# A change to a kernel

A Trainium2 kernel in raw Bass. Each change is traced through the code before it is run; then its result is given, and at the end why.

## The inputs

From the reference program:

~~~python
D_MODEL = 1024
BATCH = 1
SEQ = 1024
DEPTH = 1
N_HEADS = 8
HEAD_DIM = 64
N_KV_HEADS = 2
GROUP = N_HEADS // N_KV_HEADS
ATTN_WIDTH = N_HEADS * HEAD_DIM
KV_WIDTH = 2 * N_KV_HEADS * HEAD_DIM
N_NSA_BRANCHES = 3
CMP_BLOCK = 32
CMP_STRIDE = 16
CMP_HIDDEN = 64
SEL_BLOCK = 64
SEL_TOP_N = 16
WINDOW = 512
Q_BLOCK = 128
POOL_GROUPS = 4
POOL_GROUP_DIM = 128
POOL_WIDTH = POOL_GROUPS * POOL_GROUP_DIM
POOL_WINDOWS = (2, 4, 8, 16)
N_MIXERS = 2
D_FF = 4 * D_MODEL
IN_WIDTH = ATTN_WIDTH + N_NSA_BRANCHES * KV_WIDTH + N_NSA_BRANCHES * N_HEADS + POOL_WIDTH + N_MIXERS * D_MODEL
EPS = 1e-6
NEG = -1e30
FORCE = 1e6
kernel_name = "nsa_pool_gated_hybrid"
_drawn_inputs = setup_inputs
def setup_inputs(seed: int = 0) -> dict:
    key = jax.random.key(seed)
    ks = jax.random.split(key, 16)
    def nrm(k, shape, fan_in):
        return jax.random.normal(k, shape, jnp.float32) * (fan_in ** -0.5)
    def gain(k, shape):
        return 1.0 + 0.02 * jax.random.normal(k, shape, jnp.float32)
    return {
        "x": jax.random.normal(ks[0], (BATCH, SEQ, D_MODEL), jnp.float32),
        "norm1_g": gain(ks[1], (DEPTH, D_MODEL)),
        "w_in": nrm(ks[2], (DEPTH, D_MODEL, IN_WIDTH), D_MODEL),
        "cmp_pe": 0.02 * jax.random.normal(ks[3], (DEPTH, 2, CMP_BLOCK, HEAD_DIM), jnp.float32),
        "cmp_w1": nrm(ks[4], (DEPTH, 2, CMP_BLOCK, HEAD_DIM, CMP_HIDDEN), CMP_BLOCK * HEAD_DIM),
        "cmp_w2": nrm(ks[5], (DEPTH, 2, CMP_HIDDEN, HEAD_DIM), CMP_HIDDEN),
        "w_attn_proj": nrm(ks[6], (DEPTH, ATTN_WIDTH, D_MODEL), ATTN_WIDTH),
        "w_pool": nrm(ks[7], (DEPTH, POOL_GROUPS, POOL_GROUP_DIM, POOL_GROUP_DIM), POOL_GROUP_DIM),
        "pool_scale": gain(ks[8], (DEPTH, POOL_WIDTH)),
        "w_pool_proj": nrm(ks[9], (DEPTH, POOL_WIDTH, D_MODEL), POOL_WIDTH),
        "w_out": nrm(ks[10], (DEPTH, D_MODEL, D_MODEL), D_MODEL),
        "norm2_g": gain(ks[11], (DEPTH, D_MODEL)),
        "w_ff1": nrm(ks[12], (DEPTH, D_MODEL, D_FF), D_MODEL),
        "w_ff2": nrm(ks[13], (DEPTH, D_FF, D_MODEL), D_FF),
        "final_g": gain(ks[14], (D_MODEL,)),
    }
def setup_inputs(seed=0):
    import zlib
    import numpy as np
    out = dict(_drawn_inputs(seed))
    spreads = {}
    factors = {'norm1_g': 4.742,
     'cmp_pe': 200.0,
     'pool_scale': 18.338,
     'norm2_g': 13.312,
     'final_g': 23.653}
    for name, (base, spread) in spreads.items():
        noise = np.random.default_rng([zlib.crc32(name.encode()), seed]).standard_normal(out[name].shape)
        drawn = base * np.exp(spread * noise) if base else spread * noise
        out[name] = __import__('jax').numpy.asarray(drawn.astype(out[name].dtype))
    for name, factor in factors.items():
        out[name] = (out[name] * factor).astype(out[name].dtype)
    return out
~~~

## The kernel

This version passes the check below. Parts that the changes do not touch are left out, as marked.

~~~python
import concourse.bass as bass
from concourse import mybir
from contextlib import ExitStack
def hybrid_trunk(nc, x, norm1_g, w_in, cmp_pe, cmp_w1, cmp_w2, w_attn_proj, w_pool, pool_scale,
                 w_pool_proj, w_out, norm2_g, w_ff1, w_ff2, final_g, out):
    f32 = mybir.dt.float32
    f32r = mybir.dt.float32r
    ALU = mybir.AluOpType
    ACT = mybir.ActivationFunctionType
    P = 128
    S, D = x.shape[1], x.shape[2]
    KT = D // P
    TT = S // P
    HALF = 512
    FF = w_ff1.shape[2]
    HEADS, HD, GROUPS = 8, 64, 2
    GR = HEADS // GROUPS
# ... lines 18 to 29 left out
    U_POOL, U_GATE, U_KC, U_VC, U_KS, U_VS, U_KW, U_VW, U_Q = 0, 4, 5, 6, 7, 8, 9, 10, 11
# ... lines 31 to 35 left out
    HK = KT // 2
    PAIRS = FF // (2 * P)
    RP = 2
    ROUNDS = PAIRS // RP
    I_B11, I_B21, I_T2, I_T1, I_T3, I_B22, I_T4, N_PROD = 0, 1, 2, 3, 4, 5, 6, 7
    QUADS = KT // 4
# ... lines 42 to 46 left out
    HALVES = 2 * KT
# ... lines 48 to 57 left out
    with ctx:
        def sem(name):
            return ctx.enter_context(nc.semaphore(name))
# ... lines 61 to 73 left out
        ident = place("ident", [P, P])
        ones = place("ones", [P, P])
        gcol = place("gcol", [P, GAINS])
        g2, psc, gf = gcol[:, 0:KT], gcol[:, KT:KT + 4], gcol[:, KT + 4:]
        qscale = place("qscale", [P, N1])
        ssum = place("ssum", [P, TT])
        msq = place("msq", [P, TT])
# ... lines 81 to 175 left out
        TAIL = cursor[0]
# ... lines 177 to 187 left out
        TILE = HALF * 4
# ... lines 189 to 210 left out
        sums = [[at(f"csum{b}_{e}", [P, HALF], left[b] if e == 0 else spare[b]) for e in range(2)] for b in range(4)]
# ... lines 212 to 232 left out
        ost = at("ost", [P, 4, D], TAIL)
        sqs = at("sqs", [P, 2, HALF], TAIL + 8 * TILE)
        sqf = at("sqf", [P, 2, HALF], TAIL + 10 * TILE)
        cursor[0] = ARENA + 32768
        xF = place("xF", [P, KT, S])
        psU = ctx.enter_context(nc.psum_tensor("psU", [P, 4, HALF], f32))
        psX = ctx.enter_context(nc.psum_tensor("psX", [P, 4, HALF], f32))
        psS0 = psU[:, 0:2, :].rearrange("p b n -> p (b n)")
        psS1 = psU[:, 2:4, :].rearrange("p b n -> p (b n)")
        proj = nc.dram_tensor("proj_scratch", [N1 * P, S], f32).ap()
# ... lines 243 to 249 left out
        u_done = sem("u_done")
# ... lines 251 to 279 left out
        res = [sem("res0"), sem("res1")]
        pre_ready, op_raw, op_hi, op_lo = sem("pre_ready"), sem("op_raw"), sem("op_hi"), sem("op_lo")
        up_in, dn_in = [sem(f"up_in{c}") for c in range(4)], [sem(f"dn_in{c}") for c in range(4)]
        t_ready, copied, summed = sem("t_ready"), sem("copied"), sem("summed")
        sq_ready = sem("sq_ready")
        sq_sum, ms_done, root2, inv_ready = sem("sq_sum"), sem("ms_done"), sem("root2"), sem("inv_ready")
        relued, squared, hid_hi, hid_lo, hid_sum = sem("relued"), sem("squared"), sem("hid_hi"), sem("hid_lo"), sem("hid_sum")
        st_res, ld_res = sem("st_res"), [sem(f"ld_res{c}") for c in range(4)]
        added = [[sem(f"added{b}_{e}") for e in range(2)] for b in range(4)]
        fin_sq, fin_x, fin_add = sem("fin_sq"), sem("fin_x"), sem("fin_add")
        fin_ss, fin_rms, fin_r, fin_t = sem("fin_ss"), sem("fin_rms"), sem("fin_r"), sem("fin_t")
        fin_o = [sem("fin_oV"), sem("fin_oA")]
        st_out = [sem(f"st_out{c}") for c in range(4)]
        def raw_need(n):
            twice = [c for c in range(N3, N4 + 1) if c <= n and c % 2 == n % 2]
            return 16 * (n // 2 + 1) + 16 * len(twice)
        def proj_col(n):
            return O_POOL + P * n if n < U_GATE else O_GATE if n == U_GATE else O_GATE - 6 * P + P * (n - U_KC) if n < U_Q \
                else P * (n - U_Q)
        first_block = [0]
# ... lines 300 to 320 left out
        g1b = psU[:, 2:4]
# ... lines 322 to 325 left out
        def up_done(p, i):
            return 2 * N5 + DONE_ROUND * (p // RP) + N_PROD * (p % RP) + i + 1
# ... lines 328 to 340 left out
        def item_done(g):
            r, c = divmod(g, ITEMS)
            k, i = divmod(c, N_PROD)
            return up_done(RP * r + k, i) if k < RP else down_done(r, k - RP, i, 1)
# ... lines 345 to 352 left out
        HID_AT = {I_T2: 0, I_T3: 1, I_B22: 2, I_T4: 3}
        HID_NAME = ("A11", "A22", "A12", "S1")
        HID_LO = ("A11", "A22", "A12", "S2", "S1", "S3", "S4")
        def tokens(c):
            return slice(HALF, 2 * HALF) if c in (1, 3) else slice(0, HALF)
# ... lines 358 to 361 left out
        HI_ORDER = [(name, j) for j in range(HK) for name in ("A11", "S3")] + \
                   [(name, j) for j in range(HK) for name in ("A12", "A22", "S1", "S2", "S4")]
        LO_ORDER = [(name, j) for j in range(HK) for name in ("A11", "S3")] + \
                   [(name, j) for j in range(HK) for name in ("A12", "S2", "S1", "S4", "A22")]
        RAW_ORDER = [("S3", j) for j in range(HK)] + [(name, j) for j in range(HK) for name in ("S1", "S2", "S4")]
        PRODUCTS = (("A11", "X"), ("A12", "Z"), ("S2", "X"), ("S1", "Y"), ("S3", "X"), ("S4", "Y"), ("A22", "X"))
        def up_bank(p, which):
            q = p % RP
            return {"X": psU[:, 2 * (p // RP % 2) + q], "Y": psX[:, q], "Z": psX[:, 2 + q]}[which]
        def down_bank(r, d, which, e):
            return {"X": psU[:, 2 * ((r + 1 + d) % 2) + e], "Y": psX[:, e], "Z": psX[:, 2 + e]}[which]
        def down_place(d, c, e):
            m = 4 * d + 2 * (c in (1, 2)) + e
# ... lines 375 to 380 stand in the diff
        def turn_bank(t, q):
            return psX[:, 2 * (t % 2) + q]
        block = ctx.enter_context(nc.Block())
        @block.sync
        def _(sp):
            def load(n, src, slot):
                sp.wait_ge(w_hi, n - 1)
                sp.wait_ge(w_lo, n - 1)
                sp.dma_start(wraw[:, slot], src).then_inc(w_raw[slot], 16)
# ... lines 390 to 396 left out
            for lo, src in ((0, norm2_g[0]), (KT, pool_scale[0]), (KT + 4, final_g)):
                gain_rows = src.rearrange("(k p) -> k p", p=P)
# ... lines 399 to 405 left out
            def load_unit(n):
                if n < N1:
                    load(n, w_in_u[:, :, bass.ds(proj_col(n), P)], n % 2)
                elif n < N3:
# ... lines 410 to 423 left out
            def load_shifted(dst, unit, s):
                src = rows(unit).rearrange("(g d) t -> d g t", d=HD)
                sp.dma_start(dst[0:HD], src).then_inc(s, 16)
                sp.dma_start(dst[HD:P, :, 0:S - 1], src[:, :, 1:S]).then_inc(s, 16)
            def load_twice(dst, unit, s):
                src = rows(unit).rearrange("(g d) t -> d g t", d=HD)
                for side in range(2):
                    sp.dma_start(dst[side * HD:(side + 1) * HD], src).then_inc(s, 16)
            def load_q(it):
# ... lines 433 to 435 left out
                src = proj[U_Q * P + g * GR * HD:U_Q * P + (g + 1) * GR * HD, i * P:(i + 1) * P]
# ... lines 437 to 538 left out
            def store_res(m):
                for h in range(2):
                    cols = slice(h * HALF, (h + 1) * HALF)
                    sp.wait_ge(res[h], m + 1)
                    sp.dma_start(resid[m * P:(m + 1) * P, cols], xT[:, m, cols]).then_inc(st_res, 16)
# ... lines 544 to 546 left out
            def load_set(n, c):
                r, k = divmod(n, SETS)
                p, d = RP * r + k, k - RP
                half, side = divmod(c, 2)
                if k < RP:
                    src = w_ff1_u[:, HK * half:HK * (half + 1), (2 * p + side) * P:(2 * p + side + 1) * P]
                    dst = raw[c][:]
                else:
                    src = w_ff2_u[:, HK * r + half:HK * (r + 1):2, 4 * P * d + 2 * P * side:4 * P * d + 2 * P * (side + 1)]
                    dst = raw[c][:].rearrange("p (q e) n -> p q (e n)", q=RP)
                sp.dma_start(dst, src).then_inc(up_in[c], 16)
            def load_down(m, split):
                sp.wait_ge(w_lo, split)
                sp.dma_start(raw_dn[m % 4][:], w_ff2_u[:, HK * (ROUNDS - 1):HK * ROUNDS, m * P:(m + 1) * P]).then_inc(dn_in[m % 4], 16)
            N_SETS = SETS * (ROUNDS - 1) + RP
# ... lines 562 to 566 left out
            for n in range(1, N_SETS):
                past = N5 + N_PROD * (n - 1)
                sp.wait_ge(w_lo, past + I_T1 + 1)
                load_set(n, 0)
                sp.wait_ge(t_ready, 4 * n)
                load_set(n, 2)
                sp.wait_ge(w_lo, past + I_T3 + 1)
                load_set(n, 1)
                sp.wait_ge(w_lo, past + I_B22 + 1)
                load_set(n, 3)
# ... lines 577 to 584 stand in the diff
                    sp.wait_ge(added[b][e], 16 * QUADS * (ROUNDS - 1))
            for i in range(HALVES):
                m, cols = i % KT, slice(i // KT * HALF, (i // KT + 1) * HALF)
                if i >= 4:
                    sp.wait_ge(ld_res[i % 4], 16 * (i // 4))
                sp.dma_start(xF[:, m, cols], resid[m * P:(m + 1) * P, cols]).then_inc(ld_res[i % 4], 16)
            for t in range(TT // 2):
                store_out(t)
# ... lines 593 to 599 stand in the diff
            def link(ins):
                count[0] += 1
                ins.then_inc(chain_p, 1)
                pool.wait_ge(chain_p, count[0])
            link(pool.memset(ident[:], 0.0))
            link(pool.affine_select(out=ident[:], in_=ident[:], compare_op=ALU.not_equal, fill=1.0, base=0,
                                    pattern=[[-1, P]], channel_multiplier=1))
            pool.memset(epsb[:], EPS)
            pool.memset(ones[:], 1.0).then_inc(consts, 1)
# ... lines 609 to 648 left out
            for m in range(HK):
                for h in range(2):
                    s = 2 * m + h
                    pool.wait_ge(res[h], m + 1)
                    xs = xT[:, m, h * HALF:(h + 1) * HALF]
                    if m == 0:
                        pool.tensor_tensor(sqa[:, h * HALF:(h + 1) * HALF], xs, xs, ALU.mult).then_inc(sq_sum, 1)
# ... lines 656 to 661 left out
            pool.wait_ge(st_res, 16 * HALVES)
            for r in range(ROUNDS - 1):
                for d in range(QUADS):
                    for c in range(4):
                        for e in range(2):
                            rows, cols = down_place(d, c, e)
                            if c == 3:
                                pool.wait_ge(copied, copied_down(r, d, 3, e))
# ... lines 670 to 672 left out
                            pool.dma_start(resid[rows, cols], sums[b][e][:], accum_op=ALU.add).then_inc(added[b][e], 16)
        @block.scalar
        def _(act):
            def split_hi(n, slot, raw_count, first=False, used=None):
                act.wait_ge(w_raw[slot], raw_count)
                if not first:
                    act.wait_ge(u_done, 2 * (n - 1) if used is None else used)
                nc.scalar.activation(whi[:, slot], wraw[:, slot], ACT.Copy).then_inc(w_hi, 1)
# ... lines 681 to 687 left out
            def root(t):
                act.wait_ge(ss_ready, t + 1)
                nc.scalar.activation(msq[:, t:t + 1], ssum[:, t:t + 1], ACT.Sqrt, scale=1.0 / D, bias=epsb[:]).then_inc(rms_ready, 1)
# ... lines 691 to 774 left out
            def exponentials(it, r, k):
# ... lines 776 to 779 left out
                nc.scalar.activation(PB[it % 2][:, r, lo:hi], PB[it % 2][:, r, lo:hi], ACT.Exp,
                                     scale=2.0 ** -(g * GR + r + 1), bias=nb[:, it % 2, r, k:k + 1],
                                     accum_out=esum[:, it % 2, r, k:k + 1]).then_inc(exp_done, 1)
            def prob_hi(B, kind):
# ... lines 784 to 786 left out
                nc.scalar.activation(pth[:, B % 2], psX[:, B % 2], ACT.Copy).then_inc(pt_hi, 1)
            def out_half(it):
# ... lines 789 to 791 left out
                nc.scalar.activation(otmp[:], psX[HD:P, 2], ACT.Copy).then_inc(o_half, 1)
            def gate_hi(q, h):
                act.wait_ge(u_done, 2 * (NZ + q) + h + 1)
                if q:
                    act.wait_ge(st_z[h], 16 * q)
                nc.scalar.activation(zst[:, h], psX[:, 3], ACT.Tanh, scale=0.5).then_inc(z_ready, 1)
# ... lines 798 to 823 left out
            def part_hi(dst, src):
                nc.scalar.activation(dst, src, ACT.Copy).then_inc(yo_hi, 1)
# ... lines 826 to 835 left out
            def mixed(m, u):
                act.wait_ge(xr_t, m + 1)
                nc.scalar.activation(xT[:, 0:4, bass.ds(P * m, P)],
                                     psX[:, 2 * u].rearrange("p (k t) -> p k t", k=4), ACT.Copy).then_inc(xT_a, 1)
                for h in range(2):
                    act.wait_ge(c_sum, 2 * m + h + 1)
                    nc.scalar.activation(ahi[:, bass.ds(m, 1), h * HALF:(h + 1) * HALF], ct[:, h:h + 1], ACT.Copy,
                                         scale=0.5).then_inc(c_hi, 1)
# ... lines 844 to 848 left out
            def item_hi(g):
                n, i = divmod(g, N_PROD)
                if g < N_LAST:
                    if i in (I_B11, I_B21):
                        act.wait_ge(up_in[2 * i], 16 * (n + 1))
                    if i == I_B22:
                        act.wait_ge(up_in[3], 16 * (n + 1))
                    if i in (I_T1, I_T2, I_T3, I_T4):
                        act.wait_ge(t_ready, 4 * n + {I_T1: 1, I_T2: 2, I_T3: 3, I_T4: 4}[i])
# ... lines 858 to 860 left out
                if g < 2:
                    act.wait_ge(u_done, 2 * (N5 - 1))
                elif g < RING:
                    act.wait_ge(u_done, 2 * N5)
                elif g < N_LAST + RING:
                    act.wait_ge(u_done, item_done(g - RING))
                else:
                    act.wait_ge(u_done, up_done(PAIRS - 1, N_PROD - 1))
                nc.scalar.activation(weights_of(g)[0], raw_of(g), ACT.Copy).then_inc(w_hi, 1)
            def op_high(name, j):
                dst = ops[name, j, 0][:]
                if name in ("S1", "S2", "S4"):
                    act.wait_ge(op_raw, RAW_ORDER.index((name, j)) + 1)
                    nc.scalar.activation(dst, raws[name, j][:], ACT.Copy).then_inc(op_hi, 1)
                elif name == "S3":
                    act.wait_ge(op_raw, RAW_ORDER.index((name, j)) + 1)
                    nc.scalar.activation(dst, raws[name, j][:], ACT.Copy, scale=g2[:, j:j + 1]).then_inc(op_hi, 1)
                else:
                    m, h = {"A11": (j, 0), "A12": (j + HK, 0), "A22": (j + HK, 1)}[name]
                    act.wait_ge(res[h], m + 1)
# ... lines 881 to 886 stand in the diff
            for m in range(KT):
                n = N4 + m
                if m < KT - 1:
                    split_hi(n + 1, (n + 1) % 2, raw_need(n + 1))
                else:
# ... lines 892 to 894 left out
                if m < HK:
                    op_high("A11", j)
                    act.wait_ge(res[1], m + 1)
                    if j < HK - 1:
                        pre_product(j)
                    op_high("S3", j)
                else:
# ... lines 902 to 904 left out
                    square_x(m, 0)
                    op_high("A22", j)
                    if j == HK - 1:
                        item_hi(2)
                    for name in ("S1", "S2"):
# ... lines 910 to 925 stand in the diff
                if d:
                    act.wait_ge(added[b][e], 16 * (QUADS * r + d))
                else:
                    act.wait_ge(hid_sum, 4 * (RP * r + e + 1))
                    act.wait_ge(hid_lo, hid_counts(RP * r + e)[0] + 3)
                nc.scalar.activation(sums[b][e][:], down_bank(r, d, which, e), ACT.Copy).then_inc(copied, 1)
            def hidden_hi(p, c):
                t = sums[SUM_TILE[c]][p % RP][:]
                act.wait_ge(relued, 4 * p + c + 1)
                nc.scalar.activation(t, t, ACT.Square).then_inc(squared, 1)
                if c < 3 or p >= PAIRS - RP:
                    if p == 1 and c == 0:
                        act.wait_ge(st_res, 16 * HALVES)
                    act.wait_ge(squared, 4 * p + c + 1)
                    nc.scalar.activation(hid[HID_NAME[c], p % RP, 0][:], t, ACT.Copy).then_inc(hid_hi, 1)
            def hidden_sums_hi(p, names):
                for name in names:
                    act.wait_ge(hid_sum, 4 * p + ("S1", "S2", "S4", "S3").index(name) + 1)
                    nc.scalar.activation(hid[name, p % RP, 0][:], hid_raw[name, p % RP][:], ACT.Copy).then_inc(hid_hi, 1)
            def root2_of():
                for h in range(2):
                    act.wait_ge(ms_done, 2)
                    nc.scalar.activation(inv2[:, h * HALF:(h + 1) * HALF], psU[:, 2 + h], ACT.Sqrt, scale=1.0 / D, bias=epsb[:]).then_inc(root2, 1)
            for r in range(ROUNDS):
                for k in range(SETS if r < ROUNDS - 1 else RP):
                    p, d = RP * r + k, k - RP
# ... lines 952 to 975 stand in the diff
                cols = slice(h * HALF, (h + 1) * HALF)
                act.wait_ge(res[h], KT + m + 1)
                if m and (i - 2) % KT and i >= 2:
# ... lines 979 to 985 stand in the diff
            def result(t):
# ... lines 987 to 994 stand in the diff
                square_f(i)
                if i == KT + 1:
                    root_f(0)
                if i in (KT + 3, KT + 5):
# ... lines 999 to 1003 left out
        def _(dve):
# ... lines 1005 to 1016 left out
            def normalize(t):
                dve.wait_ge(rms_ready, t + 1)
                nc.vector.reciprocal(msq[:, t:t + 1], msq[:, t:t + 1]).then_inc(rstd_ready, 1)
                dve.wait_ge(rstd_ready, t + 1)
                xs = xt[:, t, :].rearrange("p (h n) -> p h n", h=2)
                nc.vector.scalar_tensor_tensor(out=xs, in0=xs, scalar=msq[:, t:t + 1], in1=g1b,
                                               op0=ALU.mult, op1=ALU.mult).then_inc(xs_ready, 1)
# ... lines 1024 to 1049 left out
            nc.vector.tensor_copy(gcol[:], psU[:, 3, 0:GAINS]).then_inc(gain_ready, 1)
            h_low(7)
            def evac_proj(n, slot, col, reuse=None):
                dve.wait_ge(u_done, 2 * n + 2 if n else 3)
                if reuse is not None:
                    dve.wait_ge(st_proj[slot], reuse)
                nc.vector.tensor_scalar(stage[:, slot, HALF:], psU[:, proj_bank(n, 1)], qscale[:, col], None, ALU.mult).then_inc(ev[1], 1)
# ... lines 1057 to 1072 left out
            def take_y(s):
                k, h = s // 2, s % 2
                ps = wait_misc()
                nc.vector.tensor_scalar(yraw[:, k, h * HALF:(h + 1) * HALF], ps, psc[:, k:k + 1], None,
                                        ALU.mult).then_inc(misc_ev, 1)
# ... lines 1078 to 1082 left out
            def key_lo(b, dst, src):
                dve.wait_ge(k_hi, b + 1)
                nc.vector.tensor_tensor(dst[HD:P], src[HD:P], dst[HD:P].bitcast(f32), ALU.subtract).then_inc(k_ready, 1)
# ... lines 1086 to 1174 left out
            def maxima(it, r):
# ... lines 1176 to 1189 left out
                nc.vector.tensor_tensor_reduce(out=row[:, r, a:b], in0=psS1[:, 0:b - a], in1=TW[:, (WIN_TILES + 1) * P - (b - a):],
                                               scale=1.0, scalar=-3e38, op0=ALU.add, op1=ALU.max, accum_out=mx[:, it % 2, r, 1:2])
# ... lines 1192 to 1252 left out
            for h in range(2):
                cols = slice(h * HALF, (h + 1) * HALF)
                part_lo(ylo[:, :, cols], yraw[:, :, cols], yhi[:, :, cols], h + 1)
            part_lo(olo[:, 0:2], oraw[0][:], ohi[:, 0:2], 3)
            for h in range(2):
                cols = slice(h * HALF, (h + 1) * HALF)
# ... lines 1259 to 1261 left out
            def mix(n, m, u):
# ... lines 1263 to 1275 left out
                for h in range(2):
                    cols = slice(h * HALF, (h + 1) * HALF)
# ... lines 1278 to 1309 left out
            def op_rawly(name, j):
# ... lines 1311 to 1315 left out
                if name == "S1":
                    dve.wait_ge(pre_ready, j + 1)
                    src, other, col, op1 = xT[:, m, HALF:], dst, m, ALU.add
                elif name == "S2":
                    dve.wait_ge(op_raw, RAW_ORDER.index(("S1", j)) + 1)
                    src, other, col, op1 = xT[:, j, 0:HALF], raws["S1", j][:], j, ALU.subtract
                else:
                    dve.wait_ge(op_raw, RAW_ORDER.index(("S2", j)) + 1)
                    src, other, col, op1 = xT[:, m, 0:HALF], raws["S2", j][:], m, ALU.add
                nc.vector.scalar_tensor_tensor(out=dst, in0=src, scalar=g2[:, col:col + 1], in1=other,
                                               op0=ALU.mult, op1=op1).then_inc(op_raw, 1)
            def op_low(name, j):
# ... lines 1328 to 1332 left out
                if name == "S3":
                    src, col = raws[name, j][:], j
                else:
                    col, h = {"A11": (j, 0), "A12": (j + HK, 0), "A22": (j + HK, 1)}[name]
                    src = xT[:, col, h * HALF:(h + 1) * HALF]
                nc.vector.scalar_tensor_tensor(out=lo, in0=src, scalar=g2[:, col:col + 1], in1=hi, op0=ALU.mult,
                                               op1=ALU.subtract).then_inc(op_lo, 1)
            def residual(m, h):
                n, cols = N4 + m, slice(h * HALF, (h + 1) * HALF)
# ... lines 1342 to 1384 left out
            def norm2_factor(h):
                cols = slice(h * HALF, (h + 1) * HALF)
                dve.wait_ge(root2, h + 1)
                nc.vector.reciprocal(inv2[:, cols], inv2[:, cols]).then_inc(inv_ready, 1)
            SUM_BANK = ("Z", "X", "Y", "X")
            def add_up(p, i):
                c = SUM_AT[i]
                t = sums[SUM_TILE[c]][p % RP][:]
                dve.wait_ge(copied, copied_up(p, (0, 2, 1)[c]))
                dve.wait_ge(u_done, up_done(p, i))
                nc.vector.tensor_tensor(t, up_bank(p, SUM_BANK[c]), t, ALU.add).then_inc(summed, 1)
            def relu(p, c):
                r, q = divmod(p, RP)
                t = sums[SUM_TILE[c]][q][:]
                if not p:
                    dve.wait_ge(inv_ready, 1 + c % 2)
                if c == 3:
                    dve.wait_ge(u_done, up_done(p, I_T4))
                    if r:
                        dve.wait_ge(added[3][q], 16 * QUADS * r)
                    src = up_bank(p, "X")
                else:
                    dve.wait_ge(summed, summed_up(p, c))
                    src = t
                nc.vector.scalar_tensor_tensor(out=t, in0=src, scalar=0.0, in1=inv2[:, tokens(c)], op0=ALU.max,
                                               op1=ALU.mult).then_inc(relued, 1)
            def hidden_lo(p, c):
                name = HID_NAME[c]
                done = hid_counts(p)[0] + c + 1
                dve.wait_ge(hid_hi, done)
                nc.vector.tensor_tensor(hid[name, p % RP, 1][:], sums[SUM_TILE[c]][p % RP][:],
                                        hid[name, p % RP, 0][:].bitcast(f32), ALU.subtract).then_inc(hid_lo, 1)
            def hidden_sums(p, names):
                q = p % RP
                a11, a12, a22, a21 = (sums[b][q][:] for b in range(4))
                s1, s2, s3, s4 = (hid_raw[name, q][:] for name in ("S1", "S2", "S3", "S4"))
                for name in names:
                    if name == "S1":
                        dve.wait_ge(squared, 4 * p + 4)
                        nc.vector.tensor_tensor(s1, a21, a22, ALU.add).then_inc(hid_sum, 1)
                    elif name == "S2":
                        dve.wait_ge(hid_sum, 4 * p + 1)
                        nc.vector.tensor_tensor(s2, a11, s1, ALU.subtract).then_inc(hid_sum, 1)
                    elif name == "S3":
                        nc.vector.tensor_tensor(s3, a11, a21, ALU.subtract).then_inc(hid_sum, 1)
                    else:
                        dve.wait_ge(hid_sum, 4 * p + 2)
                        nc.vector.tensor_tensor(s4, a12, s2, ALU.add).then_inc(hid_sum, 1)
            def hidden_sums_lo(p, names):
                q = p % RP
                for name in names:
                    dve.wait_ge(hid_hi, hid_count(p, name))
                    nc.vector.tensor_tensor(hid[name, q, 1][:], hid_raw[name, q][:], hid[name, q, 0][:].bitcast(f32),
                                            ALU.subtract).then_inc(hid_lo, 1)
            def add_down(r, d, i, e):
                c = SUM_AT[i]
                t = sums[SUM_TILE[c]][e][:]
                dve.wait_ge(copied, copied_down(r, d, (0, 2, 1)[c], e))
                dve.wait_ge(u_done, down_done(r, d, i, e))
                nc.vector.tensor_tensor(t, down_bank(r, d, SUM_BANK[c], e), t, ALU.add).then_inc(summed, 1)
            for r in range(ROUNDS):
                for k in range(SETS if r < ROUNDS - 1 else RP):
# ... lines 1447 to 1472 stand in the diff
                                add_down(r, d, i, e)
# ... lines 1474 to 1490 stand in the diff
            def add_square_f(i):
                h, m = divmod(i, KT)
                if m:
                    dve.wait_ge(fin_sq, i + 1)
                    if m > 1:
                        dve.wait_ge(fin_add, i - h - 1)
                    nc.vector.tensor_tensor(sqs[:, h], sqs[:, h], sqf[:, i % 2], ALU.add).then_inc(fin_add, 1)
            def inverse_f(h):
                dve.wait_ge(fin_rms, h + 1)
                nc.vector.reciprocal(msq[:, 4 * h:4 * h + 4], msq[:, 4 * h:4 * h + 4]).then_inc(fin_r, 1)
                dve.wait_ge(fin_r, h + 1)
# ... lines 1502 to 1524 stand in the diff
        @block.tensor
        def _(pe):
            def three(ps, slot, k, w, hi, lo, cols, start, stop):
                nc.tensor.matmul(ps, whi[:, slot, w], hi[:, k, cols], start=start, stop=False)
                nc.tensor.matmul(ps, whi[:, slot, w], lo[:, k, cols], start=False, stop=False)
                return nc.tensor.matmul(ps, wlo[:, slot, w], hi[:, k, cols], start=False, stop=stop)
# ... lines 1531 to 1534 left out
            def part(h, k0, k1, slot, hi, lo, bank, before=None):
                for k in range(k0, k1):
                    if before:
                        before(h, k)
                    last = three(psU[:, bank + h], slot, k, k, hi, lo, slice(h * HALF, (h + 1) * HALF), k == 0, k == KT - 1)
                if k1 == KT:
                    last.then_inc(u_done, 1)
            pe.wait_ge(consts, 1)
            def keep_clock(n):
                for _ in range(n):
                    nc.tensor.matmul(psU[:, 0, 0:P], ident[:], ones[:], start=True, stop=True)
            keep_clock(1)
            pe.wait_ge(g1_in, 16)
            for h in range(2):
                last = nc.tensor.matmul(psU[:, 2 + h], ones[0:1, :], g1row[:, h * HALF:(h + 1) * HALF], start=True, stop=True)
# ... lines 1550 to 1573 left out
            nc.tensor.transpose(psU[:, 3, 0:GAINS], grow[:], ident[0:GAINS, 0:GAINS]).then_inc(gain_t, 1)
# ... lines 1575 to 1584 left out
            def gate_unit(n, slot, before):
                pe.wait_ge(w_lo, n + 1)
                for h in range(2):
                    cols = slice(h * HALF, (h + 1) * HALF)
# ... lines 1589 to 1593 left out
                    last.then_inc(u_done, 1)
# ... lines 1595 to 1821 left out
            def up_product(p, i):
                name, which = PRODUCTS[i]
# ... lines 1824 to 1828 left out
                if i == 0 and r == 0:
                    pe.wait_ge(res[q], KT - 1)
                elif i == 0:
                    pe.wait_ge(copied, copied_down(r - 1, 0, 3, q))
                elif i == I_B21 and r:
                    pe.wait_ge(summed, summed_down(r - 1, 1, 0, q))
                elif i == I_T2:
                    pe.wait_ge(copied, copied_up(p, 0))
                elif i == I_T1 and r:
                    pe.wait_ge(summed, summed_down(r - 1, 1, 2, q))
                elif i == I_T3:
                    pe.wait_ge(copied, copied_up(p, 1))
                elif i == I_B22:
                    pe.wait_ge(copied, copied_up(p, 2))
# ... lines 1843 to 1852 left out
                last.then_inc(u_done, 1)
            def down_product(r, d, i, e):
                name, which = PRODUCTS[i]
# ... lines 1856 to 1862 left out
                elif i == 0 and r:
                    pe.wait_ge(copied, copied_down(r - 1, 1, 3, e))
# ... lines 1865 to 1868 left out
                elif i == I_T2:
                    pe.wait_ge(copied, copied_down(r, d, 0, e))
                elif i == I_T1:
                    pe.wait_ge(summed, summed_down(r, 0, 2, e) if d else summed_up(RP * r + e, 2))
                elif i == I_T3:
                    pe.wait_ge(copied, copied_down(r, d, 1, e))
                elif i == I_B22:
                    pe.wait_ge(copied, copied_down(r, d, 2, e))
# ... lines 1877 to 1879 left out
                for q in range(RP):
# ... lines 1881 to 1884 left out
                    nc.tensor.matmul(ps, hi[:, w], a, start=first and q == 0, stop=False, skip_group_check=more)
                    nc.tensor.matmul(ps, hi[:, w], b, start=False, stop=False, skip_group_check=more)
                    last = nc.tensor.matmul(ps, lo[:, w], a, start=False, stop=q == RP - 1, skip_group_check=more)
                last.then_inc(u_done, 1)
            def down_part(g, h, ps, first):
                hi, lo = weights_of(g)
                for k in range(HK):
                    q, t = divmod(k, 2)
                    name = (("A11", "A12"), ("S1", "A22"))[h][t]
                    if first:
                        pe.wait_ge(hid_lo, hid_count(RP * (ROUNDS - 1) + q, name))
# ... lines 1896 to 1899 left out
                last.then_inc(u_done, 1)
            def norm2_sums():
                pe.wait_ge(sq_sum, 2 * KT)
                for h in range(2):
                    nc.tensor.matmul(psU[:, 2 + h], ones[:], sqa[:, h * HALF:(h + 1) * HALF], start=True, stop=True).then_inc(ms_done, 1)
            for r in range(ROUNDS):
                for p in range(RP * r, RP * (r + 1)):
                    for i in range(N_PROD):
                        up_product(p, i)
                        if p == 0 and i == I_T2:
                            norm2_sums()
                if r == ROUNDS - 1:
                    break
                for d in range(QUADS):
                    for i in range(N_PROD):
                        for e in range(2):
# ... lines 1916 to 1941 stand in the diff
                if i < KT:
                    pe.wait_ge(w_lo, N5 + N_LAST + i + 1)
                if i < 2:
                    pe.wait_ge(copied, copied_down(ROUNDS - 2, 1, 3, i))
                elif i < 4:
                    pe.wait_ge(relued, 4 * (PAIRS - RP + i - 2) + 4)
                else:
                    pe.wait_ge(res[(i - 4) // KT], KT + (i - 4) % KT + 1)
                down_part(N_LAST + i % KT, h, psU[:, i % 4], i % KT == 0)
                if i == KT + 1:
                    square_sums(0)
                if KT + 2 <= i < KT + 6:
                    last_turn(i - KT - 2, 0, KT)
# ... lines 1955 to 1966 stand in the diff
def kernel(**inputs):
    import numpy as _np
    import concourse.bacc as _bacc
    from concourse import mybir as _mybir
    from concourse.bass_utils import run_bass_kernel_spmd as _run
# ... lines 1972 to 1984 left out
~~~

## The check

Each version is built for the chip and then run in the instruction-level simulator with its race detector on. The run must end, and the outputs must be finite and agree with the reference within bounds. A version can fail by a data race, a semaphore race, a deadlock, NaN or inf, wrong values, a read of memory that it has not written, or a refusal by the build. The simulator fills memory that was never written with NaN and refuses most reads of bytes that still belong to an earlier tile. The race detector takes semaphore waits and drains, with what follows from them, as order. Queue order serves between TensorE's matmuls and transposes, except in the row-tile case below; on another engine it does not order a compute instruction's write after an earlier compute instruction's read, whatever the distance. It also counts as data races, when nothing orders them, two engines on one PSUM bank and 32-partition quadrant, reads included; two matmuls from different row tiles of one tiling mode into one bank and quadrant; and two Pool instructions in which different Q7 cores both read or both write the same 16 partitions, the cores being counted from each operand's start partition. A wait on an engine's compute instruction covers its earlier compute instructions. Most reads of SBUF or PSUM bytes last written under another tensor's name are refused, padding included.

## Change 1, to the kernel above

~~~diff
--- before.py
+++ after.py
@@ -375,6 +375,8 @@
             return slice(m * P, (m + 1) * P), tokens(c)
         def fin_bank(t):
             return (psU if t >= 6 else psX)[:, 2 * (t % 2):2 * (t % 2) + 2].rearrange("p b n -> p (b n)")
+        def fin_half(t, c):
+            return (psU if t >= 6 else psX)[:, 2 * (t % 2) + c]
         TURNS = (0, 1, 2, 3, 4, 5, 7, 6)
         def sum_bank(h):
             return psU[:, 0, 0:4] if h else psX[:, 3, 0:4]
@@ -577,8 +579,10 @@
             for m in range(KT):
                 load_down(m, N5 + N_LAST - N_PROD + (I_T3, I_T3, I_T4, I_T4)[m] + 1 if m < 4 else N5 + N_LAST + m - 4 + 1)
             def store_out(t):
-                sp.wait_ge(fin_o[t % 2], t // 2 + 1)
-                sp.dma_start(out[0, t * P:(t + 1) * P, :], ost[:, t % 4]).then_inc(st_out[t % 4], 16)
+                for c in range(2):
+                    cols = slice(c * HALF, (c + 1) * HALF)
+                    sp.wait_ge(fin_o[t % 2], 2 * (t // 2) + c + 1)
+                    sp.dma_start(out[0, t * P:(t + 1) * P, cols], ost[:, t % 4, cols]).then_inc(st_out[t % 4], 16)
             sp.wait_ge(u_done, up_done(PAIRS - 1, N_PROD - 1))
             for b in range(4):
                 for e in range(2):
@@ -593,7 +597,7 @@
             for t in range(TT // 2, TT):
                 store_out(t)
             for c in range(4):
-                sp.wait_ge(st_out[c], 32)
+                sp.wait_ge(st_out[c], 64)
         @block.gpsimd
         def _(pool):
             count = [0]
@@ -881,6 +885,14 @@
                     nc.scalar.activation(dst, xT[:, m, h * HALF:(h + 1) * HALF], ACT.Copy, scale=g2[:, m:m + 1]).then_inc(op_hi, 1)
             def pre_product(j):
                 nc.scalar.activation(raws["S1", j][:], xT[:, j, HALF:], ACT.Copy, scale=g2[:, j:j + 1]).then_inc(pre_ready, 1)
+            COPY_AT = {0: (0, "X"), I_T2: (1, "X"), I_T1: (2, "Y"), I_T4: (3, "X")}
+            def copy_up(p, i):
+                r, q = divmod(p, RP)
+                b, which = COPY_AT[i]
+                act.wait_ge(u_done, up_done(p, i))
+                if r:
+                    act.wait_ge(added[b][q], 16 * QUADS * r)
+                nc.scalar.activation(sums[b][q][:], up_bank(p, which), ACT.Copy).then_inc(copied, 1)
             def square_x(m, h):
                 act.wait_ge(sq_sum, 2 * m + h)
                 nc.scalar.activation(sqt[:], xT[:, m, h * HALF:(h + 1) * HALF], ACT.Square).then_inc(sq_ready, 1)
@@ -910,16 +922,9 @@
                         op_high(name, j)
                     if j == HK - 1:
                         item_hi(3)
+                        copy_up(0, 0)
                     op_high("S4", j)
                     square_x(m, 1)
-            COPY_AT = {0: (0, "X"), I_T2: (1, "X"), I_T1: (2, "Y"), I_T4: (3, "X")}
-            def copy_up(p, i):
-                r, q = divmod(p, RP)
-                b, which = COPY_AT[i]
-                act.wait_ge(u_done, up_done(p, i))
-                if r:
-                    act.wait_ge(added[b][q], 16 * QUADS * r)
-                nc.scalar.activation(sums[b][q][:], up_bank(p, which), ACT.Copy).then_inc(copied, 1)
             def copy_down(r, d, i, e):
                 b, which = COPY_AT[i]
                 act.wait_ge(u_done, down_done(r, d, i, e))
@@ -952,24 +957,23 @@
                     for i in range(N_PROD):
                         g = item(r, N_PROD * k + i)
                         tail = i == 0 and 1 <= k <= RP and r < ROUNDS - 1
-                        if k < RP and i in (0, I_T2, I_T1):
+                        if k < RP and i in (0, I_T2, I_T1) and p + i:
                             copy_up(p, i)
-                        if tail:
+                        if tail and k == RP:
                             hidden_sums_hi(p - 1, ("S2", "S1"))
                         if k >= RP and i in COPY_AT:
                             for e in range(2):
                                 copy_down(r, d, i, e)
-                        if tail:
+                        if tail and k == RP:
                             hidden_sums_hi(p - 1, ("S3", "S4"))
                         item_hi(g + RING)
+                        if tail and k < RP:
+                            hidden_sums_hi(p - 1, ("S2", "S1", "S3", "S4"))
                         if p == 0 and i == I_T2:
                             root2_of()
-                        if p == 0 and i == I_B22:
+                        if p == 0 and i == I_T3:
                             hidden_hi(p, 0)
-                        if p == 0 and i == I_T4:
-                            for c in (1, 2, 3):
-                                hidden_hi(p, c)
-                        if k < RP and p and i in HID_AT:
+                        if k < RP and i in HID_AT and p + HID_AT[i]:
                             hidden_hi(p, HID_AT[i])
             def square_f(i):
                 h, m = divmod(i, KT)
@@ -979,7 +983,8 @@
                     act.wait_ge(fin_add, (i - 2) - (i - 2) // KT)
                 nc.scalar.activation(sqf[:, i % 2] if m else sqs[:, h], xF[:, m, cols], ACT.Square).then_inc(fin_sq, 1)
                 act.wait_ge(fin_sq, i + 1)
-                nc.scalar.activation(xF[:, m, cols], xF[:, m, cols], ACT.Copy, scale=gf[:, m:m + 1]).then_inc(fin_x, 1)
+                if i < HALVES - 1:
+                    nc.scalar.activation(xF[:, m, cols], xF[:, m, cols], ACT.Copy, scale=gf[:, m:m + 1]).then_inc(fin_x, 1)
             def root_f(h):
                 act.wait_ge(fin_ss, h + 1)
                 nc.scalar.activation(msq[:, 4 * h:4 * h + 4], sum_bank(h), ACT.Sqrt, scale=1.0 / D, bias=epsb[:]).then_inc(fin_rms, 1)
@@ -987,8 +992,10 @@
                 act.wait_ge(fin_r, t // 4 + 1)
                 act.wait_ge(fin_t, TURNS.index(t) + 1)
                 if t >= 4:
-                    act.wait_ge(st_out[t % 4], 16)
-                nc.scalar.activation(ost[:, t % 4], fin_bank(t), ACT.Copy, scale=msq[:, t:t + 1]).then_inc(fin_o[1], 1)
+                    act.wait_ge(st_out[t % 4], 32)
+                for c in range(2):
+                    nc.scalar.activation(ost[:, t % 4, c * HALF:(c + 1) * HALF], fin_half(t, c), ACT.Copy,
+                                         scale=msq[:, t:t + 1]).then_inc(fin_o[1], 1)
             for m in range(RING, KT):
                 item_hi(N_LAST + m)
             for i in range(HALVES):
@@ -1447,26 +1454,22 @@
                     p, d = RP * r + k, k - RP
                     for i in range(N_PROD):
                         g = item(r, N_PROD * k + i)
-                        if i == 0 and 1 <= k <= RP and r < ROUNDS - 1:
+                        tail = i == 0 and 1 <= k <= RP and r < ROUNDS - 1
+                        if tail and k == RP:
                             hidden_sums(p - 1, ("S1", "S2", "S4"))
-                            if k == RP:
-                                hidden_sums_lo(p - 1, ("S2", "S1"))
+                            hidden_sums_lo(p - 1, ("S2", "S1"))
                             hidden_sums(p - 1, ("S3",))
+                        if tail:
                             item_lo(g - 1 + RING)
                             combine(g - 1 + RING)
                         if k < RP and i in SUM_AT:
                             if i != I_T4:
                                 add_up(p, i)
-                            if p:
+                            if p == 0 and i == I_T3:
+                                relu(p, 0)
+                            if p or i != I_B21:
                                 relu(p, SUM_AT[i])
-                        if p == 0 and i == I_B22:
-                            relu(p, 0)
-                        if p == 0 and i == I_T4:
-                            for c in (1, 2, 3):
-                                relu(p, c)
                         if k < RP and i == I_T4:
-                            if not p:
-                                hidden_lo(p, 1)
                             hidden_lo(p, 2)
                         if k >= RP and i in SUM_AT and i != I_T4:
                             for e in range(2):
@@ -1474,17 +1477,16 @@
                         if k >= RP or i != I_T4 or r == ROUNDS - 1:
                             item_lo(g + RING)
                             combine(g + RING)
-                        if i == 0 and 1 <= k <= RP and r < ROUNDS - 1:
-                            if k < RP:
-                                hidden_sums_lo(p - 1, ("S2", "S1"))
+                        if tail and k < RP:
+                            hidden_sums(p - 1, ("S1", "S2", "S4", "S3"))
+                            hidden_sums_lo(p - 1, ("S2", "S1"))
+                        if tail:
                             hidden_sums_lo(p - 1, ("S3", "S4"))
-                        if p == 0 and i in (I_T1, I_T3):
-                            norm2_factor(i == I_T3)
-                        if p == 0 and i == I_B22:
+                        if p == 0 and i in (I_T2, I_T1):
+                            norm2_factor(i == I_T1)
+                        if k < RP and i == (I_T2 if p else I_T3):
                             hidden_lo(p, 0)
-                        if k < RP and p and i == I_T2:
-                            hidden_lo(p, 0)
-                        if k < RP and p and i == I_T3:
+                        if k < RP and i == I_T3:
                             hidden_lo(p, 1)
                         if k < RP and i == I_T4 and r == ROUNDS - 1:
                             hidden_lo(p, 3)
@@ -1502,23 +1504,29 @@
             def result(t):
                 dve.wait_ge(fin_t, TURNS.index(t) + 1)
                 if t >= 4:
-                    dve.wait_ge(st_out[t % 4], 16)
-                nc.vector.tensor_scalar(ost[:, t % 4], fin_bank(t), msq[:, t:t + 1], None, ALU.mult).then_inc(fin_o[0], 1)
+                    dve.wait_ge(st_out[t % 4], 32)
+                for c in range(2):
+                    nc.vector.tensor_scalar(ost[:, t % 4, c * HALF:(c + 1) * HALF], fin_half(t, c), msq[:, t:t + 1], None,
+                                            ALU.mult).then_inc(fin_o[0], 1)
             for m in range(RING, KT):
                 item_lo(N_LAST + m)
             for i in range(HALVES):
                 m, h = i % KT, i // KT
                 cols = slice(h * HALF, (h + 1) * HALF)
+                if i == HALVES - 1:
+                    add_square_f(i - 1)
                 dve.wait_ge(ld_res[i % 4], 16 * (i // 4 + 1))
                 dve.wait_ge(u_done, last_done(i))
                 nc.vector.tensor_tensor(xF[:, m, cols], psU[:, i % 4], xF[:, m, cols], ALU.add).then_inc(res[h], 1)
-                if i:
+                if 0 < i < HALVES - 1:
                     add_square_f(i - 1)
                 if i == KT + 2:
                     inverse_f(0)
                 if i in (KT + 3, KT + 5):
                     result(i - KT - 3)
-            add_square_f(HALVES - 1)
+            dve.wait_ge(res[1], 2 * KT)
+            dve.wait_ge(fin_add, 2 * (KT - 1) - 1)
+            nc.vector.tensor_scalar(sqf[:, 0], xF[:, KT - 1, HALF:], gf[:, KT - 1:KT], None, ALU.mult).then_inc(fin_x, 1)
             inverse_f(1)
             for t in (4, 6):
                 result(t)
@@ -1916,26 +1924,35 @@
                             down_product(r, d, i, e)
             def last_turn(t, k0, k1):
                 h = t // 4
-                if k0 == 0:
-                    if t == 1:
+                for k in range(k0, k1):
+                    if t == 1 and k == 0:
                         pe.wait_ge(fin_rms, 1)
-                    elif 2 <= t < 6:
-                        pe.wait_ge(fin_o[t % 2], t // 2)
-                    elif t >= 6:
-                        pe.wait_ge(res[1], KT + (6 if t == 6 else 8))
-                    if t == 6:
+                    elif 2 <= t < 6 and k == 0:
+                        pe.wait_ge(fin_o[t % 2], 2 * (t // 2))
+                    elif t == 7 and k % 4 == 0:
+                        pe.wait_ge(res[1], KT + 7 + k // 4)
+                    elif t == 6 and k == 4:
+                        pe.wait_ge(res[1], KT + 6)
+                    elif t == 6 and k == 0:
                         pe.wait_ge(fin_rms, 2)
-                for k in range(k0, k1):
                     pe.wait_ge(fin_x, KT * h + k + 1)
-                    last = nc.tensor.transpose(fin_bank(t)[:, k * P:(k + 1) * P], xF[:, k, t * P:(t + 1) * P], ident[:])
-                if k1 == KT:
+                    src = sqf[:, 0, (t - 4) * P:(t - 3) * P] if h and k == KT - 1 else xF[:, k, t * P:(t + 1) * P]
+                    last = nc.tensor.transpose(fin_bank(t)[:, k * P:(k + 1) * P], src, ident[:])
+                if k1 == (KT // 2 if t == 6 else KT):
                     last.then_inc(fin_t, 1)
             def square_sums(h):
-                pe.wait_ge(fin_add, (KT - 1) * (h + 1))
+                pe.wait_ge(fin_add, (KT - 1) * (h + 1) - h)
                 if h:
                     pe.wait_ge(res[1], KT + 5)
                 for t in range(4):
                     last = nc.tensor.matmul(sum_bank(h)[:, t:t + 1], sqs[:, h, t * P:(t + 1) * P], ones[:, 0:1], start=True, stop=True)
+                if not h:
+                    last.then_inc(fin_ss, 1)
+            def last_square_sums():
+                pe.wait_ge(fin_sq, HALVES)
+                for t in range(4):
+                    last = nc.tensor.matmul(sum_bank(1)[:, t:t + 1], sqf[:, 1, t * P:(t + 1) * P], ones[:, 0:1], start=False, stop=True,
+                                            skip_group_check=True)
                 last.then_inc(fin_ss, 1)
             for i in range(HALVES):
                 h = i // KT
@@ -1955,12 +1972,16 @@
                 if i == HALVES - 2:
                     last_turn(4, 0, 6)
                     last_turn(5, 0, 6)
-            last_turn(7, 0, 7)
+            for t in (4, 5):
+                last_turn(t, 6, 7)
             square_sums(1)
-            last_turn(4, 6, KT)
-            last_turn(5, 6, KT)
-            last_turn(7, 7, KT)
-            last_turn(6, 0, KT)
+            last_turn(7, 0, 4)
+            last_turn(6, 4, 7)
+            last_turn(7, 4, 7)
+            last_square_sums()
+            for t in (4, 5, 7, 6):
+                last_turn(t, 7, KT)
+            last_turn(6, 0, 4)
 _INS = ['x', 'norm1_g', 'w_in', 'cmp_pe', 'cmp_w1', 'cmp_w2', 'w_attn_proj', 'w_pool', 'pool_scale',
         'w_pool_proj', 'w_out', 'norm2_g', 'w_ff1', 'w_ff2', 'final_g']
 _OUTS = [((1, 1024, 1024), 'float32')]
~~~

### Trace

1. Hunks in diff order.
   - `fin_half(t, c)`: one bank of a `fin_bank` pair.
   - `store_out`: two half stores per token tile, on `fin_o`, `st_out`; final wait 32 becomes 64.
   - ACT: `copy_up` is defined earlier, and `copy_up(0, 0)` is issued before `op_high("S4", 3)`; touches `sums[0][0]`, `copied`.
   - ACT main loop: `hidden_sums_hi` for k < RP follows `item_hi`; the p = 0 `hidden_hi` calls move.
   - ACT `square_f`: the last scaled copy (i = 15) is dropped, so `fin_x` loses one ACT increment.
   - ACT and DVE `result`: two half writes, two `fin_o` increments, `st_out` wait 32.
   - DVE main loop: sums, `relu`, `norm2_factor` and `hidden_lo` are reordered.
   - DVE tail: `add_square_f(14)` goes before the last add, `add_square_f(15)` is gone, and a new `tensor_scalar` into `sqf[:, 0]` increments `fin_x`.
   - PE: `last_turn` waits per k, `square_sums(1)` covers one block less, `last_square_sums` accumulates into `psU[:, 0, 0:4]`, and the tail calls are reordered.

2. Stores. `fin_o[0]` counts t = 0, 2, 4, 6 at two each. `store_out` waits `2 * (t // 2) + c + 1`: 1, 2 for t = 0 and 7, 8 for t = 6. Each tile adds 32 to `st_out[t % 4]`. The reuse at t ≥ 4 waits 32, both halves of the earlier tile, and the second pair of stores follows that result. The end value is 64. Closed by `sp.wait_ge(st_out[c], 64)`.

3. Turn banks. t = 2 waits `fin_o[0]` ≥ 2, both halves of t = 0; t = 4 and 5 wait 4. For t = 7, k = 0..3 is psU bank 2, last read by the add at i = 14 (`res[1]` = 15 = `KT + 7 + 0`); k = 4 needs 16, bank 3, i = 15. For t = 6, k = 4 is bank 1, i = 13, `res[1]` = 14 = `KT + 6`. Its k = 0 half, bank 0, waits `fin_rms` 2, after ACT reads the sums. `fin_t` rises for 4, 5, 7 at k1 = 8 and for 6 at k1 = 4, in the order of `TURNS`. Closed.

4. Does p = 0 deadlock in the reordered loops? ACT at I_T2 issues `item_hi`, then `root2_of`; PE runs `norm2_sums` after its I_T2 product. DVE runs `norm2_factor(0)` at I_T2 and `(1)` at I_T1 (index 3). At I_T3 (index 4) it runs `relu(0, 0)` and `relu(0, SUM_AT[I_T3])`. ACT at I_T3 does `item_hi`, `hidden_hi(0, 0)`, `hidden_hi(0, 1)`, waiting `relued` 1 and 2. DVE `item_lo` needs only the `item_hi` already ahead of those. No circle on the printed lines.

5. k = 1 tail: ACT issues `item_hi(g + RING)`, then waits `hid_sum`. DVE issues `item_lo`, then S1, S2, S4, S3, matching the index tuple in `hidden_sums_hi`. The lows go S2, S1, S3, S4, the order of both the high copies and `HID_LO`. Closed.

6. `copy_up(0, 0)` waits for PE's first product, which needs the A11 parts and weight item 0. Whether DVE reaches those before it needs S4, and what shared the bytes of `sums[0][0]`, lies in lines left out. No finding.

7. `fin_x`. ACT now gives 15 increments, i = 0..14. The 16th is DVE's `nc.vector.tensor_scalar(sqf[:, 0], ...).then_inc(fin_x, 1)`. PE waits `fin_x` ≥ `KT * h + k + 1`: 15 for k = 6 of the second half, 16 for k = 7. Can DVE's increment stand in for ACT's fifteenth?
   - DVE waits before it are `res[1]` ≥ 16 and `fin_add` ≥ 13, both raised by DVE itself.
   - Thirteen adds are i = 1..7 and 9..14. `add_square_f(14)` waits `fin_sq` ≥ 15, which is ACT's Square of i = 14.
   - ACT's fifteenth `fin_x` is on the Copy after that Square: `act.wait_ge(fin_sq, i + 1)`, then `activation(xF[:, m, cols], ..., ACT.Copy, ...)`. DVE's `fin_sq` wait is satisfied before this Copy completes.
   - The DVE add at i = 15 also waits `u_done` for `down_part` 15. PE reaches that after `last_turn(5, 0, 6)`, whose highest wait is `fin_x` ≥ 14. That covers ACT's i = 13 Copy only.
   - `ld_res` comes from loads, which no printed line ties to the i = 14 Copy.

   So 14 from ACT plus one from DVE makes 15 with ACT's Copy of `xF[:, 6, HALF:]` unfinished. PE's `last_turn(4, 6, 7)` waits 15 and then reads that slice. The removed `add_square_f(HALVES - 1)` waited `fin_sq` 16, which ACT issues after the i = 14 Copy; that wait left with it. The architecture page of the Trainium skill says engines run in parallel and synchronize only through semaphores, so program positions on DVE and ACT order nothing here. In time the Copy probably ends first, yet no wait establishes that. The wait at 15 can be met by different increments.

8. The new operands. `sqf[:, 0]` was written by ACT at i = 14 and read by `add_square_f(14)`; `fin_add` ≥ 13 orders the overwrite. `sqf[:, 1]` for i = 15 waits `fin_add` 12, the add of i = 13. `src` for k = 7 takes `sqf[:, 0, (t - 4) * P:...]`, waited by `fin_x` 16. These are SBUF operands, legal for DVE and PE.

9. Accumulation into `sum_bank(1)`. `square_sums(1)` issues four matmuls on columns 0..3 of bank 0, each `start=True`. The PSUM page of the Trainium skill states that a first-flag matmul clears the written bits of the whole 2 KiB bank over the quadrants it writes. After t = 3 only column 3 has its bit set. The transposes between use banks 2, 1 and 3 only. `last_square_sums` uses `start=False`: columns 0, 1, 2 overwrite, and column 3 adds. Tokens 512..895 then have a mean square from one of eight blocks, and a reciprocal root far too large, roughly 2.8 times. `skip_group_check=True` does not restore the bits. The step 7 race concerns the wait for k = 6, which PE passes just before this.

10. Other waits. `square_sums(1)` waits `fin_add` ≥ 8 · 2 − 2 − 1 = 13, which is exact. `last_square_sums` waits `fin_sq` 16. Root and inverse follow `fin_ss` 2. No hang in the tail.

11. Two faults stand. The wrong sums of step 9 follow from the written bits on every schedule, but show only when outputs are compared at the end. The doubly fed `fin_x` of step 7 is a missing order, independent of timing, that a race detector should meet during the run. The forecast is a semaphore race on `fin_x`, with wrong values as the alternative if the detector lets it by.

Verdict before the run: it fails with a semaphore race (chance of passing: 3 in 100).

### Result

The version failed with a semaphore race.

~~~text
SemaphoreRace: DVE (I-8134) increments semaphore 235:fin_x from 15 to 16 and is not ordered after PE (I-16150)'s wait for it >= 15, which can be met by Activation (I-4413) (incremented it to 15) and also by this update: on hardware the wait may pass after either.
~~~

## Trying a fix

Step 7 found this race: DVE's `tensor_scalar` (I-8134) takes `fin_x` to 16 without order after ACT's fifteenth increment (I-4413), so PE's wait (I-16150) for 15 is ambiguous. Step 9's cleared written bits are a second fault, which the race stopped short of showing. Both are mended.

~~~diff
--- before.py
+++ after.py
@@ -1527,4 +1527,5 @@
             dve.wait_ge(res[1], 2 * KT)
             dve.wait_ge(fin_add, 2 * (KT - 1) - 1)
+            dve.wait_ge(fin_x, HALVES - 1)
             nc.vector.tensor_scalar(sqf[:, 0], xF[:, KT - 1, HALF:], gf[:, KT - 1:KT], None, ALU.mult).then_inc(fin_x, 1)
             inverse_f(1)
@@ -1946,5 +1947,6 @@
                     pe.wait_ge(res[1], KT + 5)
                 for t in range(4):
-                    last = nc.tensor.matmul(sum_bank(h)[:, t:t + 1], sqs[:, h, t * P:(t + 1) * P], ones[:, 0:1], start=True, stop=True)
+                    last = nc.tensor.matmul(sum_bank(h)[:, t:t + 1], sqs[:, h, t * P:(t + 1) * P], ones[:, 0:1],
+                                            start=not (h and t), stop=True, skip_group_check=bool(h and t))
                 if not h:
                     last.then_inc(fin_ss, 1)
~~~

With DVE waiting for `fin_x` 15, all raised by ACT, its increment follows those PE counted; ACT's fifteenth copy needs nothing later from DVE, so no circle forms. In `square_sums(1)` only t = 0 clears the bits of bank 0; columns 1 to 3 overwrite, and all four then accumulate. The group flag follows the same-bank use in `down_product`; the comparison of values guards the sums. The remaining risk is a wrong value from the reordered p = 0 part. Chance of passing: 88 in 100.

The patched version passed the check.

The pass confirms that the two edits together satisfy the check; neither was run alone, and the patched version was not run on a chip. The patch cures the missing order and keeps the change. It gives up one overlap: DVE's last scaled copy can no longer run beside ACT's copy for i = 14. The remaining risk named for the p = 0 part, which rests on left-out lines, did not show.

## Why change 1 failed

The rule is the one for counted waits: an increment that a wait did not count is safe when ordered after the wait, or after the increments that the wait counted. Before the change ACT alone made all 16 increments of `fin_x`, in its own order, so nothing else could fill the count.

A chip could be harmed: the wait may pass after either update, and the transpose would then read blocks of `xF[:, 6, HALF:]` not yet scaled by `gf`. How often this would happen was not measured.

For the second fault, the written bits decide: a start matmul clears them over the whole bank in its quadrants, and a later matmul without start adds only where they are set. Before the change nothing was added to these sums after their start matmuls, so the clearing did no harm. No printed run showed the wrong values.

The trace in hindsight. Step 7 decided it: it named both sources of the increment and the wait they could meet. Recounted, the thirteen adds (i = 1 to 7, 9 to 14), the `fin_sq` 15 wait and the `fin_x` 14 ceiling all hold.

Step 9 also stands on the PSUM page: four starting matmuls leave only column 3's bits set, so tokens 512 to 895 lose seven of eight blocks. The run stopped before testing it, but the patched version removes it. Step 6 rested on left-out lines and was marked so. The result settles the doubt whether the race would be met before the wrong sums.

To carry over. When the last increment of a counted semaphore moves to another engine, check each wait for a lower count: the moved increment must be ordered after that wait, or after the increments that it counted, as a wait for the old engine's final increment ensures. If it is ordered after neither, the wait can be met by either. When a sum is later continued in the same PSUM bank, check that no start matmul in between clears its bits.
